# A change to a kernel

A Trainium2 kernel in Tile for eight cores. Each change is traced through the code before it is run; then its result is given, and at the end why.

## The inputs

From the reference program:

~~~python
D_MODEL = 1024
BATCH = 1
SEQ = 512
DEPTH = 2
CHUNK = 64
N_META = 16
N_HEADS_A = 8
HEAD_DIM = 64
D_A = N_HEADS_A * HEAD_DIM
N_IDX_HEADS = 8
IDX_DIM = HEAD_DIM
TOPK_MAX = 256
POOL_WINDOWS = (2, 4, 8, 16)
N_POOL_GROUPS = len(POOL_WINDOWS)
D_B = D_MODEL // 2
POOL_GROUP_DIM = D_B // N_POOL_GROUPS
Q_BLOCK = 128
ROPE_THETA = 10000.0
EPS = 1e-6
NEG_INF = -1e30
IN_WIDTHS = (D_A, HEAD_DIM, HEAD_DIM, D_A, D_B, D_B, N_IDX_HEADS * IDX_DIM, IDX_DIM, N_IDX_HEADS, 2 * D_MODEL)
D_IN = sum(IN_WIDTHS)
kernel_name = 'hybrid_dsa_pool_gated_block'
_drawn_inputs = setup_float32
def setup_float32(seed: int = 0) -> dict:
    key = jax.random.key(0)
    ks = jax.random.split(key, 12)
    def nrm(k, shape, scale):
        return scale * jax.random.normal(k, shape, jnp.float32)
    return {
        'x': nrm(ks[0], (BATCH, SEQ, D_MODEL), 1.0),
        'meta_tokens': nrm(ks[1], (N_META, D_MODEL), 1.0),
        'norm_gain': 1.0 + nrm(ks[2], (DEPTH, D_MODEL), 0.05),
        'w_in': nrm(ks[3], (DEPTH, D_MODEL, D_IN), D_MODEL ** -0.5),
        'q_norm_gain': 1.0 + nrm(ks[4], (DEPTH, HEAD_DIM), 0.05),
        'k_norm_gain': 1.0 + nrm(ks[5], (DEPTH, HEAD_DIM), 0.05),
        'pool_w': nrm(ks[6], (DEPTH, N_POOL_GROUPS, POOL_GROUP_DIM, POOL_GROUP_DIM), POOL_GROUP_DIM ** -0.5),
        'pool_b': nrm(ks[7], (DEPTH, D_B), 0.02),
        'pool_scale': 1.0 + nrm(ks[8], (DEPTH, D_B), 0.1),
        'w_branch_a': nrm(ks[9], (DEPTH, D_A, D_MODEL), D_A ** -0.5),
        'w_branch_b': nrm(ks[10], (DEPTH, D_B, D_MODEL), D_B ** -0.5),
        'w_out': nrm(ks[11], (DEPTH, D_MODEL, D_MODEL), D_MODEL ** -0.5),
    }
def setup_float32(seed=0):
    import zlib
    import numpy as np
    out = dict(_drawn_inputs(seed))
    spreads = {}
    factors = {'q_norm_gain': 8.0, 'k_norm_gain': 8.0, 'pool_b': 6.016}
    for name, (base, spread) in spreads.items():
        noise = np.random.default_rng([zlib.crc32(name.encode()), seed]).standard_normal(out[name].shape)
        drawn = base * np.exp(spread * noise) if base else spread * noise
        out[name] = jnp.asarray(drawn.astype(out[name].dtype))
    for name, factor in factors.items():
        out[name] = (out[name] * factor).astype(out[name].dtype)
    return out
def setup_inputs():
    return {k: jnp.asarray(v).astype(jnp.bfloat16) for k, v in setup_float32(0).items()}
~~~

## The kernel

This version passes the check below.

~~~python
import ml_dtypes
import numpy as np
from concourse import mybir
import concourse.bass as bass
from concourse.dve_ops import TENSOR_TENSOR_REDUCE_ADD_MAX
BF = mybir.dt.bfloat16
F16 = mybir.dt.float16
F32 = mybir.dt.float32
F32R = mybir.dt.float32r
A = mybir.AluOpType
AF = mybir.ActivationFunctionType
GROUPS = [list(range(8))]
NT = 80
EPS = 1e-6
def input_shard_spec():
    return {"x": (None, ("core_a", "core_b", "hbm"), None)}
def _core_tables():
    inv = (1.0 / (np.float32(10000.0) ** (np.arange(0, 64, 2, dtype=np.float32) / np.float32(64)))).astype(np.float32)
    tab = np.zeros((8, 128, 160 + 264), np.float32)
    for c in range(8):
        pos = np.concatenate([16 + 64 * c + np.arange(64), np.arange(16)]).astype(np.float32)
        ang = (pos[:, None] * inv[None, :]).astype(np.float32)
        cos, sin = np.cos(ang).astype(np.float32).T, np.sin(ang).astype(np.float32).T
        tab[c, :, 0:80] = np.concatenate([cos, cos, cos, cos], 0)
        tab[c, :, 80:160] = np.concatenate([sin, sin, sin, sin], 0)
        for half in range(2):
            own = (64 * np.arange(8)[:, None] + 32 * half + np.arange(32)[None, :]).reshape(-1)
            idx = np.concatenate([16 + own, 8 * half + np.arange(8)])
            vis = np.concatenate([own // 64 <= c, np.ones(8, bool)])
            tab[c, 64 * half : 64 * half + 64, 160:] = np.where(vis, -(idx * 1e-30), -1e30)[None, :]
    return tab.reshape(8 * 128, 424)
def _common_tables():
    ident = np.eye(128, dtype=np.float32)
    q = np.arange(128) % 64
    pair = (q[:, None] == q[None, :]).astype(np.float32)
    rot = np.zeros((128, 128), np.float32)
    for b in (0, 64):
        for d in range(32):
            rot[b + d + 32, b + d] = -1.0
            rot[b + d, b + d + 32] = 1.0
    rotd = np.zeros((128, 128), np.float32)
    rotd[0:64, 0:64] = rotd[0:64, 64:128] = rot[0:64, 0:64]
    sel_a, sel_b = pair.copy(), pair.copy()
    sel_a[64:], sel_b[:64] = 0.0, 0.0
    return np.concatenate([ident, sel_a, sel_b, rot, rotd], 1).astype(ml_dtypes.bfloat16)
def _pool_table():
    inv = np.zeros((4, 16), np.float32)
    for g, w in enumerate((2, 4, 8, 16)):
        inv[g] = 1.0 / np.minimum(np.arange(1, 17), w)
    return np.broadcast_to(inv.reshape(1, 64), (128, 64)).astype(np.float32)
def kernel(tc, ins, outs):
    nc = tc.nc
    ctab = nc.inline_tensor(_core_tables(), name="core_tab")
    gtab = nc.inline_tensor(_common_tables(), name="common_tab")
    itab = nc.inline_tensor(_pool_table(), name="pool_tab")
    nc.scalar.preload_act_table_set("natural_log_exp_and_others")
    pid_sp = nc.sync.partition_id()
    pid_g = nc.gpsimd.partition_id()
    with (
        tc.sbuf_pool(name="const", bufs=1) as cst,
        tc.sbuf_pool(name="wts", bufs=1) as wp2,
        tc.sbuf_pool(name="wts1", bufs=1) as wp1,
        tc.sbuf_pool(name="work", bufs=1) as wk,
        tc.sbuf_pool(name="work2", bufs=2) as wk2,
        tc.psum_pool(name="pj", bufs=8) as ppj,
    ):
        w_in = ins["w_in"]
        xr = cst.tile([NT, 1024], BF, name="xr")
        nc.sync.dma_start(out=xr[0:64, :], in_=ins["x"][0])
        nc.sync.dma_start(out=xr[64:80, :], in_=ins["meta_tokens"][:, :])
        def wsrc(l, a, b):
            return w_in[l].rearrange("(k p) n -> p k n", p=128)[:, :, a:b]
        W = [dict(), dict()]
        def load_w(l, key, gate=None):
            d = W[l]
            def hold(t):
                if gate is not None:
                    nc.gpsimd.tensor_copy(t[0:1, 0, 0:1], gate[0:1, 1, 0:1])
            if key == "I":
                t = wp2.tile([128, 8, 584], BF, name="WI")
                hold(t)
                for hf in range(2):
                    nc.sync.dma_start(out=t[:, 4 * hf : 4 * hf + 4, :], in_=wsrc(l, 2176, 2760)[:, 4 * hf : 4 * hf + 4, :])
            elif key == "Q":
                t = wp2.tile([128, 8, 640], BF, name="WQ")
                hold(t)
                nc.sync.dma_start(out=t[:], in_=wsrc(l, 0, 640))
            elif key == "G":
                t = wp2.tile([128, 8, 512], BF, name="WG")
                hold(t)
                nc.sync.dma_start(out=t[:], in_=wsrc(l, 640, 1152))
            elif key == "U":
                t = wp2.tile([128, 8, 1024], BF, name="WU")
                hold(t)
                nc.sync.dma_start(out=t[:, :, 0:512], in_=wsrc(l, 1152, 1664))
                nc.sync.dma_start(out=t[:, :, 512:1024], in_=wsrc(l, 1664, 2176))
            elif key == "M":
                t = wp1.tile([128, 8, 2048], BF, name="WM")
                hold(t)
                for hf in (1, 0):
                    nc.sync.dma_start(out=t[:, :, 1024 * hf : 1024 * hf + 1024], in_=wsrc(l, 2760 + 1024 * hf, 3784 + 1024 * hf))
            elif key == "A":
                t = wp1.tile([128, 4, 1024], BF, name="WA")
                hold(t)
                nc.sync.dma_start(out=t[:], in_=ins["w_branch_a"][l].rearrange("(k p) n -> p k n", p=128))
            elif key == "B":
                t = wp1.tile([128, 4, 1024], BF, name="WB")
                hold(t)
                nc.sync.dma_start(out=t[:], in_=ins["w_branch_b"][l].rearrange("(k p) n -> p k n", p=128))
            elif key == "O":
                t = wp1.tile([128, 8, 1024], BF, name="WO")
                hold(t)
                nc.sync.dma_start(out=t[:], in_=ins["w_out"][l].rearrange("(k p) n -> p k n", p=128))
            d[key] = t
        gb = cst.tile([128, 640], BF, name="gb")
        nc.scalar.dma_start(out=gb[:], in_=gtab[:, :])
        sv = cst.tile([40, 128], BF, name="sv")
        nc.scalar.dma_start(out=sv[0:16, :], in_=ins["norm_gain"].rearrange("l (k p) -> (l k) p", p=128))
        nc.scalar.dma_start(out=sv[16:24, :], in_=ins["pool_b"].rearrange("l (k p) -> (l k) p", p=128))
        nc.scalar.dma_start(out=sv[24:32, :], in_=ins["pool_scale"].rearrange("l (k p) -> (l k) p", p=128))
        for i, nm in enumerate(("q_norm_gain", "k_norm_gain")):
            g = ins[nm]
            r = 32 + 4 * i
            for dup_ in range(2):
                o = 64 * dup_
                nc.gpsimd.dma_start(out=sv[r : r + 2, o : o + 64], in_=g[:, :])
                nc.gpsimd.dma_start(out=sv[r + 2 : r + 4, o : o + 32], in_=g[:, 32:64])
                nc.gpsimd.dma_start(out=sv[r + 2 : r + 4, o + 32 : o + 64], in_=g[:, 0:32])
        load_w(0, "I")
        ct = cst.tile([128, 424], F32, name="ct")
        nc.sync.dma_start(out=ct[:], in_=ctab[bass.ds(pid_sp * 128, 128), :])
        load_w(0, "Q")
        pw = cst.tile([128, 8, 128], BF, name="pw")
        invt = cst.tile([128, 64], F32, name="invt")
        gf = cst.tile([128, 640], F32, name="gf")
        nc.vector.tensor_copy(gf[:], gb[:])
        idb, sel = gb[:, 0:128], (gb[:, 128:256], gb[:, 256:384])
        ident = gf[:, 0:128]
        rot = gf[:, 384:512]
        rotd = gf[0:64, 512:640]
        dup = gf[0:64, 128:256]
        invc = invt[:].rearrange("p (g t) -> p g t", g=4)
        cosT, sinT, vmask = ct[:, 0:80], ct[:, 80:160], ct[:, 160:424]
        id16 = cst.tile([128, 128], F16, name="id16")
        nc.vector.tensor_copy(id16[:], idb)
        onesr = cst.tile([128, 128], F32R, name="onesr")
        nc.vector.memset(onesr[:].bitcast(F32), 1.0 / 1024.0)
        blkr = cst.tile([128, 128], F32R, name="blkr")
        nc.vector.memset(blkr[:].bitcast(F32), 0.0)
        nc.vector.memset(blkr[0:64, 0:64].bitcast(F32), 1.0 / 64.0)
        nc.vector.memset(blkr[64:128, 64:128].bitcast(F32), 1.0 / 64.0)
        ones1 = cst.tile([128, 1], F32, name="ones1")
        nc.vector.memset(ones1[:], 1.0)
        epsc = cst.tile([128, 1], F32, name="epsc")
        nc.vector.memset(epsc[:], EPS)
        QI = cst.tile([128, 8, 128], F32, name="QI")
        nc.gpsimd.memset(QI[:], 0.0)
        QB = cst.tile([128, 4, 160], F32, name="QB")
        nc.gpsimd.memset(QB[:], 0.0)
        U = cst.tile([128, 4, 112], F32, name="U")
        nc.gpsimd.memset(U[:], 0.0)
        ps = ppj.tile([128, 8, NT], BF, name="pj", tag="pj")
        for k in range(8):
            nc.tensor.transpose(ps[:, k, :], xr[:, k * 128 : (k + 1) * 128], idb[0:NT, 0:NT])
        xT = wk2.tile([128, 8, NT], F32, name="xT")
        nc.vector.tensor_copy(xT[:], ps[:])
        ps = ppj.tile([128, 40], BF, name="pj", tag="pj")
        nc.tensor.transpose(ps[:], sv[:], idb[0:40, 0:40])
        vec = cst.tile([128, 40], F32, name="vec")
        nc.vector.tensor_copy(vec[:], ps[:])
        hps = cst.tile([128, 8], F32, name="hps")
        nc.vector.tensor_scalar(out=hps[:], in0=vec[:, 24:32], scalar1=1.0, scalar2=None, op0=A.mult)
        for l in range(2):
            last = l == 1
            Wl = W[l]
            gain = vec[:, 8 * l : 8 * l + 8]
            def bc(ap, n):
                return ap.unsqueeze(1).broadcast_to([ap.shape[0], n, ap.shape[1]])
            sq = wk.tile([128, 8, NT], F32R, name="sq", tag="LS")
            nc.scalar.activation(out=sq[:], in_=xT[:], func=AF.Square)
            xg = wk.tile([128, 8, NT], F32, name="xg", tag="t25b")
            nc.vector.tensor_tensor(out=xg[:], in0=xT[:], in1=gain.unsqueeze(2).broadcast_to([128, 8, NT]), op=A.mult)
            ps = ppj.tile([128, NT], F32, name="pj", tag="pj")
            for k in range(8):
                nc.tensor.matmul(ps[:], lhsT=onesr[:], rhs=sq[:, k, :], start=k == 0, stop=k == 7)
            rstd = wk.tile([128, NT], F32, name="rstd")
            nc.scalar.activation(out=rstd[:], in_=ps[:], func=AF.Ln, bias=epsc[:])
            nc.scalar.activation(out=rstd[:], in_=rstd[:], func=AF.Exp, scale=-0.5)
            h32 = wk.tile([128, 8, NT], F32, name="h32", tag="t25a")
            hi = wk.tile([128, 8, NT], F16, name="hi")
            lo = wk.tile([128, 8, NT], F16, name="lo")
            for hf in range(2):
                s = slice(4 * hf, 4 * hf + 4)
                nc.vector.tensor_tensor(out=h32[:, s, :], in0=xg[:, s, :], in1=bc(rstd[:], 4), op=A.mult)
                nc.scalar.copy(out=hi[:, s, :], in_=h32[:, s, :])
                nc.vector.tensor_tensor(out=lo[:, s, :], in0=h32[:, s, :], in1=hi[:, s, :], op=A.subtract)
            def proj(out, lhs, n=NT, parts=(0, 1)):
                srcs = [(hi, lo)[i] for i in parts]
                tot = 8 * len(srcs)
                i = 0
                for src in srcs:
                    for k in range(8):
                        nc.tensor.matmul(out, lhsT=lhs(k), rhs=src[:, k, 0:n], start=i == 0, stop=i == tot - 1)
                        i += 1
            def cols(Wt, a, n):
                return lambda k: Wt[:, k, a : a + n]
            WI = Wl["I"]
            def kproj(Wt, a, name):
                ps0 = ppj.tile([64, NT], F32, name="pj", tag="pj")
                proj(ps0[:], cols(Wt, a, 64))
                raw = wk.tile([64, NT], F32, name="raw" + name)
                nc.scalar.copy(out=raw[:], in_=ps0[:])
                ps = ppj.tile([128, 2, NT], F32, name="pj", tag="pj")
                nc.tensor.matmul(ps[:, 0, :], lhsT=dup, rhs=raw[:], start=True, stop=True)
                nc.tensor.matmul(ps[:, 1, :], lhsT=rotd, rhs=raw[:], start=True, stop=True)
                return ps
            ps = kproj(WI, 512, "i")
            kr = wk.tile([128, 2, NT], F32, name="kr")
            nc.vector.tensor_tensor(out=kr[:, 0, :], in0=ps[:, 0, :], in1=cosT, op=A.mult)
            nc.vector.tensor_tensor(out=kr[:, 1, :], in0=ps[:, 1, :], in1=sinT, op=A.mult)
            kir = wk.tile([128, 40], F32, name="kir")
            for hf in range(2):
                r = slice(64 * hf, 64 * hf + 64)
                for o, n, b in ((0, 32, 32 * hf), (32, 8, 64 + 8 * hf)):
                    nc.vector.tensor_tensor(out=kir[r, o : o + n], in0=kr[r, 0, b : b + n], in1=kr[r, 1, b : b + n], op=A.add)
            KI = wk.tile([128, 8, 32], F32, name="KI")
            with tc.collective(replica_groups=GROUPS, shared_outs=[KI[:]], sems=1) as cc:
                (recv,) = cc.sems
                cc.remote_dma_broadcast_einops(KI[:], kir[:, 0:32], remote_sem=recv, repeat="R p f -> S p R f")
                cc.wait_inc(recv, 16, acquire=[KI[:]])
            if l == 0:
                load_w(0, "U", gate=KI)
            ps = ppj.tile([128, 2, 4, 64], F32, name="pj", tag="pj")
            qir = wk.tile([128, 4, 64], F32, name="qir")
            for p in range(4):
                proj(ps[:, 0, p, :], cols(WI, 128 * p, 128), n=64)
            nc.scalar.copy(out=qir[:], in_=ps[:, 0])
            nc.tensor.matmul(ps[:, 1].rearrange("p a b -> p (a b)"), lhsT=rot, rhs=qir[:].rearrange("p a b -> p (a b)"), start=True, stop=True)
            qt = wk.tile([128, 2, 4, 64], F32, name="qt", tag="q1")
            nc.vector.tensor_tensor(out=qt[:, 0], in0=qir[:], in1=bc(cosT[:, 0:64], 4), op=A.mult)
            nc.vector.tensor_tensor(out=qt[:, 1], in0=ps[:, 1], in1=bc(sinT[:, 0:64], 4), op=A.mult)
            for hf in range(2):
                r = slice(64 * hf, 64 * hf + 64)
                for par in range(2):
                    i = slice(64 * par, 64 * par + 64)
                    nc.vector.tensor_tensor(out=QI[r, par::2, r], in0=qt[i, 0], in1=qt[i, 1], op=A.add)
            ps0 = ppj.tile([64, 8], F32, name="pj", tag="pj")
            for i, src in enumerate((hi, lo)):
                for k in range(8):
                    nc.tensor.matmul(ps0[:], lhsT=src[:, k, 0:64], rhs=WI[:, k, 576:584], start=i == 0 and k == 0, stop=i == 1 and k == 7)
            wrow = wk.tile([64, 8], F32, name="wrow")
            nc.scalar.copy(out=wrow[:], in_=ps0[:])
            ps = ppj.tile([128, 8], F32, name="pj", tag="pj")
            nc.tensor.matmul(ps[:], lhsT=dup, rhs=wrow[:], start=True, stop=True)
            wcol = wk.tile([128, 8], F32, name="wcol")
            nc.scalar.copy(out=wcol[:], in_=ps[:])
            R = wk.tile([128, 8, 264], F32, name="R", tag="LS")
            spm = ppj.tile([128, 8, 8], F32, name="pj", tag="pj")
            for h in range(8):
                nc.tensor.matmul(spm[:, h, :], lhsT=QI[:, h, :], rhs=kir[:, 32:40], start=True, stop=True)
            nc.scalar.activation(out=R[:, :, 256:264], in_=spm[:], func=AF.Relu)
            S = wk2.tile([128, 264], F32, name="S")
            prev = vmask
            for p in range(4):
                sp = ppj.tile([128, 2, 256], F32, name="pj", tag="pj")
                for j in range(2):
                    nc.tensor.matmul(sp[:, j, :], lhsT=QI[:, 2 * p + j, :], rhs=KI[:].rearrange("p r f -> p (r f)"), start=True, stop=True)
                if p < 3:
                    nc.scalar.activation(out=R[:, 2 * p : 2 * p + 2, 0:256], in_=sp[:], func=AF.Relu)
                else:
                    for j in range(2):
                        nc.scalar.activation(out=R[:, 6 + j, 0:256], in_=sp[:, j, :], func=AF.Relu)
                for j in range(2):
                    h = 2 * p + j
                    S = wk2.tile([128, 264], F32, name="S")
                    nc.vector.scalar_tensor_tensor(out=S[:], in0=R[:, h, :], scalar=wcol[:, h : h + 1], in1=prev, op0=A.mult, op1=A.add)
                    prev = S[:]
            NR = 11
            LN = 8 * NR
            LO = 128 - LN
            sw = wk.tile([128, 264], F32, name="sw")
            m8 = wk.tile([128, LN], F32, name="m8")
            src = S
            for r in range(NR):
                m = m8[:, 8 * r : 8 * r + 8]
                nc.vector.max(out=m, in_=src[:])
                if r < NR - 1:
                    nc.vector.match_replace(out=sw[:], in_to_replace=m, in_values=src[:], imm_value=-3e38)
                    src = sw
            m8x = wk.tile([128, LN], F32, name="m8x")
            nc.vector.tensor_copy(m8x[0:64, :], m8[64:128, :])
            nc.vector.tensor_copy(m8x[64:128, :], m8[0:64, :])
            mm = wk.tile([128, LN - LO + 1], F32, name="mm")
            thr = wk.tile([128, 4], F32, name="thr")
            nc.vector.tensor_tensor(out=mm[:], in0=m8[:, LO - 1 : LN], in1=m8x[:, LO - 1 : LN][:, ::-1], op=A.min)
            nc.vector.reduce_max(out=thr[:, 0:1], in_=mm[:], axis=mybir.AxisListType.X)
            nc.vector.tensor_tensor(out=thr[:, 1:2], in0=m8[:, LN - 1 : LN], in1=thr[:, 0:1], op=A.is_gt)
            pf = ppj.tile([1, 1], F32, name="pj", tag="pj")
            nc.tensor.matmul(pf[:], lhsT=thr[:, 1:2], rhs=ones1[:], start=True, stop=True)
            fl = wk.tile([1, 1], mybir.dt.int32, name="fl")
            nc.vector.tensor_copy(fl[:], pf[:])
            nfl = nc.vector.value_load(fl[0:1, 0:1])
            with tc.If(nfl > 0):
                g8 = wk.tile([128, 128], F32, name="g8")
                g8x = wk.tile([128, 128], F32, name="g8x")
                src = S
                for r in range(16):
                    m = g8[:, 8 * r : 8 * r + 8]
                    nc.vector.max(out=m, in_=src[:])
                    if r < 15:
                        nc.vector.match_replace(out=sw[:], in_to_replace=m, in_values=src[:], imm_value=-3e38)
                        src = sw
                nc.vector.tensor_copy(g8x[0:64, :], g8[64:128, :])
                nc.vector.tensor_copy(g8x[64:128, :], g8[0:64, :])
                nc.vector.tensor_tensor(out=sw[:, 0:127], in0=g8[:, 0:127], in1=g8x[:, 0:127][:, ::-1], op=A.min)
                nc.vector.tensor_tensor(out=sw[:, 127:128], in0=g8[:, 127:128], in1=g8x[:, 127:128], op=A.max)
                nc.vector.reduce_max(out=thr[:, 0:1], in_=sw[:, 0:128], axis=mybir.AxisListType.X)
            nc.vector.tensor_scalar(out=thr[:, 2:3], in0=thr[:, 0:1], scalar1=-1e29, scalar2=None, op0=A.max)
            m2 = wk.tile([128, 264], BF, name="m2")
            nc.vector.tensor_scalar(out=m2[:], in0=S[:], scalar1=thr[:, 2:3], scalar2=-1e30, op0=A.is_lt, op1=A.mult)
            WQ, WU = Wl["Q"], Wl["U"]
            send = wk.tile([128, 128], F32, name="send")
            send16 = send[:].bitcast(F16)
            k2 = wk.tile([128, 4, NT], F32, name="k2")
            ps = kproj(WQ, 512, "k")
            ksq = wk.tile([128, NT], F32R, name="ksq")
            nc.scalar.activation(out=ksq[:], in_=ps[:, 0, :], func=AF.Square)
            ps2 = ppj.tile([128, NT], F32, name="pj", tag="pj")
            nc.tensor.matmul(ps2[:], lhsT=blkr[:], rhs=ksq[:], start=True, stop=True)
            krs = wk.tile([128, NT], F32, name="krs")
            cs = wk.tile([128, 4, NT], F32, name="cs")
            for i in range(2):
                for j, tab in enumerate((cosT, sinT)):
                    col = 32 + 4 * i + 2 * j + l
                    nc.gpsimd.tensor_scalar(out=cs[:, 2 * i + j, :], in0=tab, scalar1=vec[:, col : col + 1], scalar2=None, op0=A.mult)
            nc.scalar.activation(out=krs[:], in_=ps2[:], func=AF.Ln, bias=epsc[:])
            nc.scalar.activation(out=krs[:], in_=krs[:], func=AF.Exp, scale=-0.5)
            nc.vector.tensor_tensor(out=k2[:, 0:2, :], in0=ps[:], in1=cs[:, 2:4, :], op=A.mult)
            nc.vector.tensor_tensor(out=k2[:, 2, :], in0=k2[:, 0, :], in1=k2[:, 1, :], op=A.add)
            nc.vector.tensor_tensor(out=k2[:, 3, :], in0=k2[:, 2, :], in1=krs[:], op=A.mult)
            nc.scalar.copy(out=send[:, 0:64], in_=k2[:, 3, 0:64])
            rest = (0,)
            ps = ppj.tile([64, NT], F32, name="pj", tag="pj")
            proj(ps[:], cols(WQ, 576, 64), parts=rest)
            vT = wk.tile([64, 16], F16, name="vT")
            nc.gpsimd.memset(send[64:128, 64:96], 0.0)
            nc.scalar.copy(out=send16[0:64, 128:192], in_=ps[:, 0:64])
            nc.scalar.copy(out=vT[:], in_=ps[:, 64:80])
            RV = wk.tile([128, 9, 128], F32, name="RV")
            RV16 = RV[:].bitcast(F16)
            ps = ppj.tile([128, 4, NT], F32, name="pj", tag="pj")
            for p in range(4):
                proj(ps[:, p, :], lambda k, p=p: WU[:, k, 128 * p : 128 * p + 128], parts=rest)
            nc.scalar.copy(out=U[:, :, 48:112], in_=ps[:, :, 0:64])
            nc.scalar.copy(out=U[:, :, 16:32], in_=ps[:, :, 64:80])
            nc.scalar.copy(out=send16[:, 192:256].rearrange("p (g t) -> p g t", g=4), in_=ps[:, :, 48:64])
            mu = wk.tile([128, 4, 16], F16, name="mu")
            with tc.collective(replica_groups=GROUPS, shared_outs=[RV[:, 1:9, :]], sems=1) as cc:
                (recv,) = cc.sems
                cc.remote_dma_broadcast_einops(RV[:, 1:9, :], send[:], remote_sem=recv, repeat="R p f -> S p R f")
                cc.wait_inc(recv, 16, acquire=[RV[:, 1:9, :]])
            nc.scalar.copy(out=RV16[:, 0, 192:256].rearrange("p (g t) -> p g t", g=4), in_=ps[:, :, 64:80])
            nc.gpsimd.tensor_copy(U[:, :, 32:48], RV16[:, bass.ds(pid_g, 1), 192:256].rearrange("p o (g t) -> p (o g) t", g=4))
            if l == 0:
                nc.sync.dma_start(out=pw[:], in_=ins["pool_w"].rearrange("l g c d -> c (l g) d"))
                nc.sync.dma_start(out=invt[:], in_=itab[:, :])
                load_w(0, "G", gate=RV)
                load_w(0, "B")
                load_w(0, "M")
                load_w(0, "A")
                load_w(0, "O")
                load_w(1, "I")
                load_w(1, "Q")
                load_w(1, "U")
                load_w(1, "G")
            psq = ppj.tile([128, 4, NT], F32, name="pj", tag="pj")
            for p in range(4):
                proj(psq[:, p, :], lambda k, p=p: WQ[:, k, 128 * p : 128 * p + 128])
            qsq = wk.tile([128, 4, NT], F32R, name="qsq")
            nc.scalar.activation(out=qsq[:], in_=psq[:], func=AF.Square)
            q1 = wk.tile([128, 3, 4, NT], F32, name="q1")
            nc.vector.tensor_tensor(out=q1[:, 0], in0=psq[:], in1=bc(cs[:, 0, :], 4), op=A.mult)
            qraw = wk.tile([128, 4, NT], F32, name="qraw")
            nc.scalar.copy(out=qraw[:], in_=psq[:])
            psr = ppj.tile([128, 4, NT], F32, name="pj", tag="pj")
            nc.tensor.matmul(psr[:].rearrange("p a b -> p (a b)"), lhsT=rot, rhs=qraw[:].rearrange("p a b -> p (a b)"), start=True, stop=True)
            nc.vector.tensor_tensor(out=q1[:, 1], in0=psr[:], in1=bc(cs[:, 1, :], 4), op=A.mult)
            ps2 = ppj.tile([128, 4, NT], F32, name="pj", tag="pj")
            nc.tensor.matmul(ps2[:].rearrange("p a b -> p (a b)"), lhsT=blkr[:], rhs=qsq[:].rearrange("p a b -> p (a b)"), start=True, stop=True)
            qrs = wk.tile([128, 4, NT], F32, name="qrs")
            nc.scalar.activation(out=qrs[:], in_=ps2[:], func=AF.Ln, bias=epsc[:])
            nc.scalar.activation(out=qrs[:], in_=qrs[:], func=AF.Exp, scale=-0.5)
            nc.gpsimd.tensor_tensor(out=q1[:, 2], in0=q1[:, 0], in1=q1[:, 1], op=A.add)
            for h in range(2):
                r = slice(64 * h, 64 * h + 64)
                nc.gpsimd.tensor_tensor(out=QB[r, :, 64 * h : 64 * h + 64], in0=q1[r, 2, :, 0:64], in1=qrs[r, :, 0:64], op=A.mult)
                if not last:
                    nc.gpsimd.tensor_tensor(out=QB[r, :, 128 + 16 * h : 144 + 16 * h], in0=q1[r, 2, :, 64:80], in1=qrs[r, :, 64:80], op=A.mult)
            psv = ppj.tile([128, 5, 64], F16, name="pj", tag="pj")
            V = wk.tile([128, 5, 64], F16, name="V")
            vs = wk.tile([64, 8, 64], F16, name="vs")
            nc.scalar.copy(out=vs[:], in_=RV16[0:64, 1:9, 128:192])
            for t in range(4):
                nc.tensor.transpose(psv[:, t, :], vs[:, 2 * t : 2 * t + 2, :].rearrange("p a b -> p (a b)"), id16[0:64, 0:64])
            nc.tensor.transpose(psv[0:16, 4, :], vT[0:64, :], id16[0:64, 0:64])
            nc.scalar.copy(out=V[:, 0:4, :], in_=psv[:, 0:4, :])
            nc.scalar.copy(out=V[0:16, 4, :], in_=psv[0:16, 4, :])
            LS = wk.tile([128, 4, 528], F32, name="LS")
            lpm = ppj.tile([128, 4, 16], F32, name="pj", tag="pj")
            for p in range(4):
                lp = ppj.tile([128, 512], F32, name="pj", tag="pj")
                qw = QB[:, p, 0:128]
                nc.tensor.matmul(lp[:], lhsT=qw, rhs=RV[:, 1:9, 0:64], start=True, stop=True)
                nc.tensor.matmul(lpm[:, p, :], lhsT=qw, rhs=k2[:, 3, 64:80], start=True, stop=True)
                nc.scalar.copy(out=LS[:, p, 0:512], in_=lp[:])
            nc.scalar.copy(out=LS[:, :, 512:528], in_=lpm[:])
            def sigmoid(out, src):
                nc.scalar.activation(out=out, in_=src, func=AF.Exp, scale=-1.0)
                nc.scalar.activation(out=out, in_=out, func=AF.Ln, bias=1.0)
                nc.scalar.activation(out=out, in_=out, func=AF.Exp, scale=-1.0)
            nt = 64 if last else NT
            def gate(key, off):
                ps = ppj.tile([128, 4, NT], F32, name="pj", tag="pj")
                for p in range(4):
                    proj(ps[:, p, 0:nt], lambda k: Wl[key][:, k, off + 128 * p : off + 128 * p + 128], n=nt, parts=rest)
                th = wk.tile([128, 4, NT], F32, name="th", tag="th")
                sigmoid(th[:, :, 0:nt], ps[:, :, 0:nt])
                sg = wk.tile([128, 4, NT], F32, name="sg" + key)
                nc.vector.tensor_tensor(out=sg[:, :, 0:nt], in0=ps[:, :, 0:nt], in1=th[:, :, 0:nt], op=A.mult)
                return sg
            sgb = gate("U", 512)
            sga = gate("G", 0)
            a1 = wk.tile([128, 4, 112], F32, name="a1")
            a2 = wk.tile([128, 3, 112], F32, name="a2")
            a3 = wk.tile([128, 2, 112], F32, name="a3")
            a4 = wk.tile([128, 1, 112], F32, name="a4")
            gp = nc.gpsimd
            gp.tensor_tensor(out=a1[:, :, 1:112], in0=U[:, :, 1:112], in1=U[:, :, 0:111], op=A.add)
            gp.tensor_tensor(out=a2[:, :, 3:112], in0=a1[:, 1:4, 3:112], in1=a1[:, 1:4, 1:110], op=A.add)
            gp.tensor_tensor(out=a3[:, :, 7:112], in0=a2[:, 1:3, 7:112], in1=a2[:, 1:3, 3:108], op=A.add)
            gp.tensor_tensor(out=a4[:, :, 15:112], in0=a3[:, 1:2, 15:112], in1=a3[:, 1:2, 7:104], op=A.add)
            pm = wk.tile([128, 4, NT], F32, name="pm")
            for g, t in enumerate((a1, a2, a3, a4)):
                gp.tensor_scalar(out=pm[:, g, 0:64], in0=t[:, 0, 48:112], scalar1=0.5 / (1 << g), scalar2=None, op0=A.mult)
                gp.tensor_tensor(out=pm[:, g, 64:80], in0=t[:, 0, 16:32], in1=invc[:, g, :], op=A.mult)
            pooled = wk.tile([128, 4, NT], F16, name="pooled")
            gp.tensor_tensor(out=pooled[:, :, 0:64], in0=pm[:, :, 0:64], in1=U[:, :, 48:112], op=A.subtract)
            gp.tensor_tensor(out=pooled[:, :, 64:80], in0=pm[:, :, 64:80], in1=U[:, :, 16:32], op=A.subtract)
            ps = ppj.tile([128, 4, NT], F32, name="pj", tag="pj")
            for g in range(4):
                nc.tensor.matmul(ps[:, g, :], lhsT=pw[:, 4 * l + g, :], rhs=pooled[:, g, :], start=True, stop=True)
            mx = wk.tile([128, 4, NT], F32, name="mx")
            for g in range(4):
                nc.vector.tensor_scalar(out=mx[:, g, :], in0=ps[:, g, :], scalar1=vec[:, 16 + 4 * l + g : 17 + 4 * l + g], scalar2=hps[:, 4 * l + g : 4 * l + g + 1], op0=A.add, op1=A.mult)
            zb = wk.tile([128, 4, NT], F16, name="zb")
            gp.tensor_tensor(out=zb[:, :, 0:nt], in0=mx[:, :, 0:nt], in1=sgb[:, :, 0:nt], op=A.mult)
            tg = wk.tile([128, 16, NT], F32, name="tg")
            def merge(fs):
                for f0 in fs:
                    ps = ppj.tile([128, 4, NT], F32, name="pj", tag="pj")
                    for j in range(4):
                        proj(ps[:, j, 0:nt], lambda k: Wl["M"][:, k, 128 * (f0 + j) : 128 * (f0 + j) + 128], n=nt, parts=rest)
                    sigmoid(tg[:, f0 : f0 + 4, 0:nt], ps[:, :, 0:nt])
            merge((8, 12, 0, 4))
            zb2 = wk.tile([128, 8, NT], F32, name="zb2", tag="t25b")
            for hf in range(2):
                ps = ppj.tile([128, 4, NT], F32, name="pj", tag="pj")
                for j in range(4):
                    f = 4 * hf + j
                    for k in range(4):
                        nc.tensor.matmul(ps[:, j, 0:nt], lhsT=Wl["B"][:, k, 128 * f : 128 * f + 128], rhs=zb[:, k, 0:nt], start=k == 0, stop=k == 3)
                nc.vector.tensor_tensor(out=zb2[:, 4 * hf : 4 * hf + 4, 0:nt], in0=ps[:, :, 0:nt], in1=tg[:, 8 + 4 * hf : 12 + 4 * hf, 0:nt], op=A.mult)
            if last:
                xrow = wk.tile([64, 1024], F32, name="xrow", tag="q1")
                for hf in range(2):
                    ps = ppj.tile([64, 4, 128], F32, name="pj", tag="pj")
                    for j in range(4):
                        nc.tensor.transpose(ps[:, j, :], xT[:, 4 * hf + j, 0:64], ident)
                    nc.scalar.copy(out=xrow[:, 512 * hf : 512 * hf + 512], in_=ps[:].rearrange("p a b -> p (a b)"))
            MF = ppj.tile([128, 512], F32, name="pj", tag="pj")
            mfm = ppj.tile([128, 16], F32, name="pj", tag="pj")
            for hf in range(2):
                nc.tensor.matmul(MF[:].rearrange("p (r h f) -> p r h f", r=8, h=2)[:, :, hf, :], lhsT=sel[hf], rhs=m2[:, 0:256].rearrange("p (r f) -> p r f", r=8), start=True, stop=True)
                nc.tensor.matmul(mfm[:, 8 * hf : 8 * hf + 8], lhsT=sel[hf], rhs=m2[:, 256:264], start=True, stop=True)
            madd = wk.tile([128, 528], F32, name="madd")
            nc.scalar.copy(out=madd[:, 0:512], in_=MF[:])
            nc.vector.tensor_copy(madd[:, 512:528], mfm[:])
            po = ppj.tile([128, 4, NT], F32, name="pj", tag="pj")
            mq = None
            if not last:
                pm_ = ppj.tile([128, 16], F32, name="pj", tag="pj")
                for p in range(4):
                    qw = QB[:, p, 128:160]
                    nc.tensor.matmul(pm_[32 * p : 32 * p + 32, :], lhsT=qw, rhs=k2[:, 3, 64:80], start=True, stop=True, tile_position=(0, 32 * p))
                st = wk.tile([128, 4], F32, name="mst")
                nc.vector.reduce_max(out=st[:, 0:1], in_=pm_[:], axis=mybir.AxisListType.X)
                nc.vector.tensor_scalar(out=st[:, 1:2], in0=st[:, 0:1], scalar1=-0.125, scalar2=None, op0=A.mult)
                Pm = wk.tile([128, 16], F16, name="Pm")
                nc.scalar.activation(out=Pm[:], in_=pm_[:], func=AF.Exp, scale=0.125, bias=st[:, 1:2], accum_out=st[:, 2:3])
                nc.vector.reciprocal(out=st[:, 3:4], in_=st[:, 2:3])
                dm = wk.tile([128, 128], F16, name="dm")
                nc.vector.tensor_scalar(out=dm[:], in0=id16[:], scalar1=st[:, 3:4], scalar2=None, op0=A.mult)
                pst = ppj.tile([16, 128], F32, name="pj", tag="pj")
                nc.tensor.matmul(pst[:], lhsT=Pm[:], rhs=dm[:], start=True, stop=True)
                PmT = wk.tile([16, 4, 2, 16], F16, name="PmT")
                nc.scalar.copy(out=PmT[:].rearrange("p a b c -> p (a b c)"), in_=pst[:])
                for h in range(2):
                    nc.tensor.matmul(po[64 * h : 64 * h + 64, :, 64:80], lhsT=V[0:16, 4, :], rhs=PmT[:, :, h, :], start=True, stop=True, skip_group_check=True)
            for p in range(4):
                st = wk2.tile([128, 4], F32, name="st")
                Lm = wk2.tile([128, 528], F32, name="Lm")
                nc.vector.custom_op(TENSOR_TENSOR_REDUCE_ADD_MAX, out=Lm[:], in0=LS[:, p, :], in1=madd[:], s0=-3e38, s1=1.0, accum_out=st[:, 0:1])
                nc.vector.tensor_scalar(out=st[:, 1:2], in0=st[:, 0:1], scalar1=-0.125, scalar2=None, op0=A.mult)
                P = wk2.tile([128, 528], F16, name="P")
                nc.scalar.activation(out=P[:], in_=Lm[:], func=AF.Exp, scale=0.125, bias=st[:, 1:2], accum_out=st[:, 2:3])
                nc.vector.reciprocal(out=st[:, 3:4], in_=st[:, 2:3])
                dg = wk2.tile([128, 128], F16, name="dg")
                nc.vector.tensor_scalar(out=dg[:], in0=id16[:], scalar1=st[:, 3:4], scalar2=None, op0=A.mult)
                pt = ppj.tile([128, 4, 128], F32, name="pj", tag="pj")
                ptm = ppj.tile([16, 128], F32, name="pj", tag="pj")
                for t in range(4):
                    nc.tensor.matmul(pt[:, t, :], lhsT=P[:, 128 * t : 128 * t + 128], rhs=dg[:], start=True, stop=True, skip_group_check=True)
                nc.tensor.matmul(ptm[:], lhsT=P[:, 512:528], rhs=dg[:], start=True, stop=True)
                PT = wk2.tile([128, 5, 2, 64], F16, name="PT")
                nc.vector.tensor_copy(PT[:, 0:4].rearrange("p a b c -> p a (b c)"), pt[:])
                nc.scalar.copy(out=PT[0:16, 4].rearrange("p b c -> p (b c)"), in_=ptm[:])
                for h in range(2):
                    o = po[64 * h : 64 * h + 64, p, 0:64]
                    for t in range(4):
                        nc.tensor.matmul(o, lhsT=V[:, t, :], rhs=PT[:, t, h, :], start=t == 0, stop=False, skip_group_check=True)
                    nc.tensor.matmul(o, lhsT=V[0:16, 4, :], rhs=PT[0:16, 4, h, :], start=False, stop=True, skip_group_check=True)
            za = wk.tile([128, 4, NT], F16, name="za")
            nc.vector.scalar_tensor_tensor(out=za[:, :, 0:nt], in0=sga[:, :, 0:nt], scalar=1.0, in1=po[:, :, 0:nt], op0=A.mult, op1=A.mult)
            z = wk.tile([128, 8, NT], F16, name="z")
            za2 = wk.tile([128, 8, NT], F32, name="za2", tag="t25a")
            for hf in range(2):
                ps = ppj.tile([128, 4, NT], F32, name="pj", tag="pj")
                for j in range(4):
                    f = 4 * hf + j
                    for k in range(4):
                        nc.tensor.matmul(ps[:, j, 0:nt], lhsT=Wl["A"][:, k, 128 * f : 128 * f + 128], rhs=za[:, k, 0:nt], start=k == 0, stop=k == 3)
                s = slice(4 * hf, 4 * hf + 4)
                nc.vector.tensor_tensor(out=za2[:, s, 0:nt], in0=ps[:, :, 0:nt], in1=tg[:, s, 0:nt], op=A.mult)
                nc.vector.tensor_tensor(out=z[:, s, 0:nt], in0=za2[:, s, 0:nt], in1=zb2[:, s, 0:nt], op=A.add)
            if not last:
                xn = wk2.tile([128, 8, NT], F32, name="xT")
                for hf in range(2):
                    ps = ppj.tile([128, 4, NT], F32, name="pj", tag="pj")
                    for j in range(4):
                        f = 4 * hf + j
                        for k in range(8):
                            nc.tensor.matmul(ps[:, j, :], lhsT=Wl["O"][:, k, 128 * f : 128 * f + 128], rhs=z[:, k, :], start=k == 0, stop=k == 7)
                    s = slice(4 * hf, 4 * hf + 4)
                    nc.vector.scalar_tensor_tensor(out=xn[:, s, :], in0=ps[:], scalar=1.0, in1=xT[:, s, :], op0=A.mult, op1=A.add)
                xT = xn
                for key in ("M", "A", "B", "O"):
                    load_w(1, key)
            else:
                ofull = wp1.tile([64, 2, 8, 512], BF, name="ofull", tag="WM")
                ob = wk.tile([64, 2, 512], BF, name="ob")
                dst = outs[0][0].rearrange("(r p) f -> p r f", p=64)
                for hf in range(2):
                    ps = ppj.tile([64, 512], F32, name="pj", tag="pj")
                    for k in range(8):
                        nc.tensor.matmul(ps[:], lhsT=z[:, k, 0:64], rhs=Wl["O"][:, k, 512 * hf : 512 * hf + 512], start=k == 0, stop=k == 7)
                    nc.vector.scalar_tensor_tensor(out=ob[:, hf, :], in0=ps[:], scalar=1.0, in1=xrow[:, 512 * hf : 512 * hf + 512], op0=A.mult, op1=A.add)
                    with tc.collective(replica_groups=GROUPS, shared_outs=[ofull[:, hf]], sems=1) as cc:
                        (recv,) = cc.sems
                        cc.remote_dma_broadcast_einops(ofull[:, hf], ob[:, hf, :], remote_sem=recv, repeat="R p f -> S p R f")
                        cc.wait_inc(recv, 16, acquire=[ofull[:, hf]])
                    nc.sync.dma_start(out=dst[:, :, 512 * hf : 512 * hf + 512], in_=ofull[:, hf])
~~~

## The check

Each version is built for the chip and then run in the instruction-level simulator with its race detector on. The run must end, and the outputs must be finite and agree with the reference within bounds. A version can fail by a data race, a semaphore race, a deadlock, NaN or inf, wrong values, a read of memory that it has not written, or a refusal by the build. The simulator fills memory that was never written with NaN and refuses most reads of bytes that still belong to an earlier tile. Tile gives a tile its slot at its first write; tiles of one tag take their slots in the order in which the code first writes them, while other ready work may be reordered; a deadlock over slots is found when the kernel is built.

## Change 1, to the kernel above

~~~diff
--- before.py
+++ after.py
@@ -112,21 +112,22 @@
                 hold(t)
                 nc.sync.dma_start(out=t[:], in_=ins["w_out"][l].rearrange("(k p) n -> p k n", p=128))
             d[key] = t
+        sv0 = cst.tile([16, 128], BF, name="sv0")
+        nc.sync.dma_start(out=sv0[:], in_=ins["norm_gain"].rearrange("l (k p) -> (l k) p", p=128))
         gb = cst.tile([128, 640], BF, name="gb")
         nc.scalar.dma_start(out=gb[:], in_=gtab[:, :])
-        sv = cst.tile([40, 128], BF, name="sv")
-        nc.scalar.dma_start(out=sv[0:16, :], in_=ins["norm_gain"].rearrange("l (k p) -> (l k) p", p=128))
-        nc.scalar.dma_start(out=sv[16:24, :], in_=ins["pool_b"].rearrange("l (k p) -> (l k) p", p=128))
-        nc.scalar.dma_start(out=sv[24:32, :], in_=ins["pool_scale"].rearrange("l (k p) -> (l k) p", p=128))
+        load_w(0, "I")
+        sv = cst.tile([24, 128], BF, name="sv")
+        nc.scalar.dma_start(out=sv[0:8, :], in_=ins["pool_b"].rearrange("l (k p) -> (l k) p", p=128))
+        nc.scalar.dma_start(out=sv[8:16, :], in_=ins["pool_scale"].rearrange("l (k p) -> (l k) p", p=128))
         for i, nm in enumerate(("q_norm_gain", "k_norm_gain")):
             g = ins[nm]
-            r = 32 + 4 * i
+            r = 16 + 4 * i
             for dup_ in range(2):
                 o = 64 * dup_
-                nc.gpsimd.dma_start(out=sv[r : r + 2, o : o + 64], in_=g[:, :])
-                nc.gpsimd.dma_start(out=sv[r + 2 : r + 4, o : o + 32], in_=g[:, 32:64])
-                nc.gpsimd.dma_start(out=sv[r + 2 : r + 4, o + 32 : o + 64], in_=g[:, 0:32])
-        load_w(0, "I")
+                nc.scalar.dma_start(out=sv[r : r + 2, o : o + 64], in_=g[:, :])
+                nc.scalar.dma_start(out=sv[r + 2 : r + 4, o : o + 32], in_=g[:, 32:64])
+                nc.scalar.dma_start(out=sv[r + 2 : r + 4, o + 32 : o + 64], in_=g[:, 0:32])
         ct = cst.tile([128, 424], F32, name="ct")
         nc.sync.dma_start(out=ct[:], in_=ctab[bass.ds(pid_sp * 128, 128), :])
         load_w(0, "Q")
@@ -164,12 +165,11 @@
             nc.tensor.transpose(ps[:, k, :], xr[:, k * 128 : (k + 1) * 128], idb[0:NT, 0:NT])
         xT = wk2.tile([128, 8, NT], F32, name="xT")
         nc.vector.tensor_copy(xT[:], ps[:])
-        ps = ppj.tile([128, 40], BF, name="pj", tag="pj")
-        nc.tensor.transpose(ps[:], sv[:], idb[0:40, 0:40])
         vec = cst.tile([128, 40], F32, name="vec")
-        nc.vector.tensor_copy(vec[:], ps[:])
-        hps = cst.tile([128, 8], F32, name="hps")
-        nc.vector.tensor_scalar(out=hps[:], in0=vec[:, 24:32], scalar1=1.0, scalar2=None, op0=A.mult)
+        for o, n, t in ((0, 16, sv0), (16, 24, sv)):
+            ps = ppj.tile([128, n], BF, name="pj", tag="pj")
+            nc.tensor.transpose(ps[:], t[:], idb[0:n, 0:n])
+            nc.vector.tensor_copy(vec[:, o : o + n], ps[:])
         for l in range(2):
             last = l == 1
             Wl = W[l]
@@ -254,70 +254,6 @@
             nc.tensor.matmul(ps[:], lhsT=dup, rhs=wrow[:], start=True, stop=True)
             wcol = wk.tile([128, 8], F32, name="wcol")
             nc.scalar.copy(out=wcol[:], in_=ps[:])
-            R = wk.tile([128, 8, 264], F32, name="R", tag="LS")
-            spm = ppj.tile([128, 8, 8], F32, name="pj", tag="pj")
-            for h in range(8):
-                nc.tensor.matmul(spm[:, h, :], lhsT=QI[:, h, :], rhs=kir[:, 32:40], start=True, stop=True)
-            nc.scalar.activation(out=R[:, :, 256:264], in_=spm[:], func=AF.Relu)
-            S = wk2.tile([128, 264], F32, name="S")
-            prev = vmask
-            for p in range(4):
-                sp = ppj.tile([128, 2, 256], F32, name="pj", tag="pj")
-                for j in range(2):
-                    nc.tensor.matmul(sp[:, j, :], lhsT=QI[:, 2 * p + j, :], rhs=KI[:].rearrange("p r f -> p (r f)"), start=True, stop=True)
-                if p < 3:
-                    nc.scalar.activation(out=R[:, 2 * p : 2 * p + 2, 0:256], in_=sp[:], func=AF.Relu)
-                else:
-                    for j in range(2):
-                        nc.scalar.activation(out=R[:, 6 + j, 0:256], in_=sp[:, j, :], func=AF.Relu)
-                for j in range(2):
-                    h = 2 * p + j
-                    S = wk2.tile([128, 264], F32, name="S")
-                    nc.vector.scalar_tensor_tensor(out=S[:], in0=R[:, h, :], scalar=wcol[:, h : h + 1], in1=prev, op0=A.mult, op1=A.add)
-                    prev = S[:]
-            NR = 11
-            LN = 8 * NR
-            LO = 128 - LN
-            sw = wk.tile([128, 264], F32, name="sw")
-            m8 = wk.tile([128, LN], F32, name="m8")
-            src = S
-            for r in range(NR):
-                m = m8[:, 8 * r : 8 * r + 8]
-                nc.vector.max(out=m, in_=src[:])
-                if r < NR - 1:
-                    nc.vector.match_replace(out=sw[:], in_to_replace=m, in_values=src[:], imm_value=-3e38)
-                    src = sw
-            m8x = wk.tile([128, LN], F32, name="m8x")
-            nc.vector.tensor_copy(m8x[0:64, :], m8[64:128, :])
-            nc.vector.tensor_copy(m8x[64:128, :], m8[0:64, :])
-            mm = wk.tile([128, LN - LO + 1], F32, name="mm")
-            thr = wk.tile([128, 4], F32, name="thr")
-            nc.vector.tensor_tensor(out=mm[:], in0=m8[:, LO - 1 : LN], in1=m8x[:, LO - 1 : LN][:, ::-1], op=A.min)
-            nc.vector.reduce_max(out=thr[:, 0:1], in_=mm[:], axis=mybir.AxisListType.X)
-            nc.vector.tensor_tensor(out=thr[:, 1:2], in0=m8[:, LN - 1 : LN], in1=thr[:, 0:1], op=A.is_gt)
-            pf = ppj.tile([1, 1], F32, name="pj", tag="pj")
-            nc.tensor.matmul(pf[:], lhsT=thr[:, 1:2], rhs=ones1[:], start=True, stop=True)
-            fl = wk.tile([1, 1], mybir.dt.int32, name="fl")
-            nc.vector.tensor_copy(fl[:], pf[:])
-            nfl = nc.vector.value_load(fl[0:1, 0:1])
-            with tc.If(nfl > 0):
-                g8 = wk.tile([128, 128], F32, name="g8")
-                g8x = wk.tile([128, 128], F32, name="g8x")
-                src = S
-                for r in range(16):
-                    m = g8[:, 8 * r : 8 * r + 8]
-                    nc.vector.max(out=m, in_=src[:])
-                    if r < 15:
-                        nc.vector.match_replace(out=sw[:], in_to_replace=m, in_values=src[:], imm_value=-3e38)
-                        src = sw
-                nc.vector.tensor_copy(g8x[0:64, :], g8[64:128, :])
-                nc.vector.tensor_copy(g8x[64:128, :], g8[0:64, :])
-                nc.vector.tensor_tensor(out=sw[:, 0:127], in0=g8[:, 0:127], in1=g8x[:, 0:127][:, ::-1], op=A.min)
-                nc.vector.tensor_tensor(out=sw[:, 127:128], in0=g8[:, 127:128], in1=g8x[:, 127:128], op=A.max)
-                nc.vector.reduce_max(out=thr[:, 0:1], in_=sw[:, 0:128], axis=mybir.AxisListType.X)
-            nc.vector.tensor_scalar(out=thr[:, 2:3], in0=thr[:, 0:1], scalar1=-1e29, scalar2=None, op0=A.max)
-            m2 = wk.tile([128, 264], BF, name="m2")
-            nc.vector.tensor_scalar(out=m2[:], in0=S[:], scalar1=thr[:, 2:3], scalar2=-1e30, op0=A.is_lt, op1=A.mult)
             WQ, WU = Wl["Q"], Wl["U"]
             send = wk.tile([128, 128], F32, name="send")
             send16 = send[:].bitcast(F16)
@@ -430,6 +366,71 @@
                 return sg
             sgb = gate("U", 512)
             sga = gate("G", 0)
+            with tc.high_priority():
+                R = wk.tile([128, 8, 264], F32, name="R", tag="LS")
+                spm = ppj.tile([128, 8, 8], F32, name="pj", tag="pj")
+                for h in range(8):
+                    nc.tensor.matmul(spm[:, h, :], lhsT=QI[:, h, :], rhs=kir[:, 32:40], start=True, stop=True)
+                nc.scalar.activation(out=R[:, :, 256:264], in_=spm[:], func=AF.Relu)
+                S = wk2.tile([128, 264], F32, name="S")
+                prev = vmask
+                for p in range(4):
+                    sp = ppj.tile([128, 2, 256], F32, name="pj", tag="pj")
+                    for j in range(2):
+                        nc.tensor.matmul(sp[:, j, :], lhsT=QI[:, 2 * p + j, :], rhs=KI[:].rearrange("p r f -> p (r f)"), start=True, stop=True)
+                    if p < 3:
+                        nc.scalar.activation(out=R[:, 2 * p : 2 * p + 2, 0:256], in_=sp[:], func=AF.Relu)
+                    else:
+                        for j in range(2):
+                            nc.scalar.activation(out=R[:, 6 + j, 0:256], in_=sp[:, j, :], func=AF.Relu)
+                    for j in range(2):
+                        h = 2 * p + j
+                        S = wk2.tile([128, 264], F32, name="S")
+                        nc.vector.scalar_tensor_tensor(out=S[:], in0=R[:, h, :], scalar=wcol[:, h : h + 1], in1=prev, op0=A.mult, op1=A.add)
+                        prev = S[:]
+                NR = 11
+                LN = 8 * NR
+                LO = 128 - LN
+                sw = wk.tile([128, 264], F32, name="sw")
+                m8 = wk.tile([128, LN], F32, name="m8")
+                src = S
+                for r in range(NR):
+                    m = m8[:, 8 * r : 8 * r + 8]
+                    nc.vector.max(out=m, in_=src[:])
+                    if r < NR - 1:
+                        nc.vector.match_replace(out=sw[:], in_to_replace=m, in_values=src[:], imm_value=-3e38)
+                        src = sw
+                m8x = wk.tile([128, LN], F32, name="m8x")
+                nc.vector.tensor_copy(m8x[0:64, :], m8[64:128, :])
+                nc.vector.tensor_copy(m8x[64:128, :], m8[0:64, :])
+                mm = wk.tile([128, LN - LO + 1], F32, name="mm")
+                thr = wk.tile([128, 4], F32, name="thr")
+                nc.vector.tensor_tensor(out=mm[:], in0=m8[:, LO - 1 : LN], in1=m8x[:, LO - 1 : LN][:, ::-1], op=A.min)
+                nc.vector.reduce_max(out=thr[:, 0:1], in_=mm[:], axis=mybir.AxisListType.X)
+                nc.vector.tensor_tensor(out=thr[:, 1:2], in0=m8[:, LN - 1 : LN], in1=thr[:, 0:1], op=A.is_gt)
+                pf = ppj.tile([1, 1], F32, name="pj", tag="pj")
+                nc.tensor.matmul(pf[:], lhsT=thr[:, 1:2], rhs=ones1[:], start=True, stop=True)
+                fl = wk.tile([1, 1], mybir.dt.int32, name="fl")
+                nc.vector.tensor_copy(fl[:], pf[:])
+            nfl = nc.vector.value_load(fl[0:1, 0:1])
+            with tc.If(nfl > 0):
+                g8 = wk.tile([128, 128], F32, name="g8")
+                g8x = wk.tile([128, 128], F32, name="g8x")
+                src = S
+                for r in range(16):
+                    m = g8[:, 8 * r : 8 * r + 8]
+                    nc.vector.max(out=m, in_=src[:])
+                    if r < 15:
+                        nc.vector.match_replace(out=sw[:], in_to_replace=m, in_values=src[:], imm_value=-3e38)
+                        src = sw
+                nc.vector.tensor_copy(g8x[0:64, :], g8[64:128, :])
+                nc.vector.tensor_copy(g8x[64:128, :], g8[0:64, :])
+                nc.vector.tensor_tensor(out=sw[:, 0:127], in0=g8[:, 0:127], in1=g8x[:, 0:127][:, ::-1], op=A.min)
+                nc.vector.tensor_tensor(out=sw[:, 127:128], in0=g8[:, 127:128], in1=g8x[:, 127:128], op=A.max)
+                nc.vector.reduce_max(out=thr[:, 0:1], in_=sw[:, 0:128], axis=mybir.AxisListType.X)
+            nc.vector.tensor_scalar(out=thr[:, 2:3], in0=thr[:, 0:1], scalar1=-1e29, scalar2=None, op0=A.max)
+            m2 = wk.tile([128, 264], BF, name="m2")
+            nc.vector.tensor_scalar(out=m2[:], in0=S[:], scalar1=thr[:, 2:3], scalar2=-1e30, op0=A.is_lt, op1=A.mult)
             a1 = wk.tile([128, 4, 112], F32, name="a1")
             a2 = wk.tile([128, 3, 112], F32, name="a2")
             a3 = wk.tile([128, 2, 112], F32, name="a3")
@@ -451,7 +452,7 @@
                 nc.tensor.matmul(ps[:, g, :], lhsT=pw[:, 4 * l + g, :], rhs=pooled[:, g, :], start=True, stop=True)
             mx = wk.tile([128, 4, NT], F32, name="mx")
             for g in range(4):
-                nc.vector.tensor_scalar(out=mx[:, g, :], in0=ps[:, g, :], scalar1=vec[:, 16 + 4 * l + g : 17 + 4 * l + g], scalar2=hps[:, 4 * l + g : 4 * l + g + 1], op0=A.add, op1=A.mult)
+                nc.vector.tensor_scalar(out=mx[:, g, :], in0=ps[:, g, :], scalar1=vec[:, 16 + 4 * l + g : 17 + 4 * l + g], scalar2=vec[:, 24 + 4 * l + g : 25 + 4 * l + g], op0=A.add, op1=A.mult)
             zb = wk.tile([128, 4, NT], F16, name="zb")
             gp.tensor_tensor(out=zb[:, :, 0:nt], in0=mx[:, :, 0:nt], in1=sgb[:, :, 0:nt], op=A.mult)
             tg = wk.tile([128, 16, NT], F32, name="tg")
~~~

### Trace

1. The diff, hunk by hunk.
   - Hunk 1: adds `sv0` [16,128] BF in `cst`, filled from `norm_gain` on the sync queue. `sv` shrinks to [24,128]. `load_w(0, "I")` moves up. The twelve q/k gain DMAs go from the gpsimd queue to the scalar queue, with `r = 16 + 4 * i`.
   - Hunk 2: one transpose of [40,128] becomes two, [16,128] and [24,128], into `vec[:, 0:16]` and `vec[:, 16:40]`. `hps` is removed.
   - Hunks 3 and 4: the scoring and threshold block (`R`, `spm`, `S`, `sp`, `sw`, `m8`, `m8x`, `mm`, `thr`, `pf`, `fl`, the `tc.If`, `m2`) moves from just after `wcol` to just after `sga = gate("G", 0)`. The part through `fl` sits under `tc.high_priority()`. Tags touched include `LS` in `wk` (bufs=1), `S` in `wk2` (bufs=2), `pj` in PSUM (8 slots).
   - Hunk 5: `scalar2` of `mx` reads `vec[:, 24 + 4 * l + g : 25 + 4 * l + g]` in place of `hps`.

2. Does each `vec` column still hold the same vector? `sv0` rows 0..15 go to columns 0..15, which `gain = vec[:, 8 * l : 8 * l + 8]` reads (0..7 for l=0, 8..15 for l=1). `sv` rows 0..7 (`pool_b`) go to 16..23 and rows 8..15 (`pool_scale`) to 24..31. For i=0, r=16: rows 16,17 are the q gain and rows 18,19 the swapped q gain, giving columns 32..35. For i=1, r=20: columns 36..39. The reader is `col = 32 + 4 * i + 2 * j + l`, so i=1, j=1, l=1 gives 39, the last column. All 24 rows are written: row pair r has both halves from `o` = 0 and 64, and pair r+2 has four pieces of 32. The mapping is unchanged.

3. Are the two transposes legal? For `sv0`, `in` is [16,128], the identity `idb[0:16, 0:16]` and the output [128,16] BF. For `sv` the sizes are 24, 24 and [128,24]. A transpose writes the input dtype to PSUM, and the Trainium skill says 2-byte transposes write pairs of slots: even counts with unit step, starting on a 4-byte boundary, land in place. 16 and 24 are even, and each output starts its own `pj` tile. Closed.

4. Is `vec` legal as both scalars of `mx`? Both are [128,1] F32 operands, so they share a dtype, and `hps` was only `vec[:, 24:32]` times 1.0. For l=1, g=3 the column is 24+4+3 = 31, inside `pool_scale`. The DMAs moved to the scalar queue are plain BF-to-BF copies with no cast, which that queue can issue. `load_w(0, "I")` comes after `def load_w`, with no gate. Closed. In space, `sv0` adds 256 bytes per partition and `hps` gives back 32 before padding; growth is small.

5. Does each name the moved block reads exist and keep its bytes at the new place? `QI`, `kir`, `KI` and `wcol` are written earlier in the iteration. Nothing between the old and new place writes them: the K, V, U and Q projections write `k2`, `send`, `RV`, `U`, `QB`, `V` and `LS`. `vmask` and `ones1` are constants. `m2` is next read by `rhs=m2[:, 0:256]`, after the new place. The names `ps`, `src` and `p` are rebound; `ps` is reassigned for the pool matmul before its next use, and `proj` has its own `src`. No value is lost.

6. Which tiles share the slot of `R`? `sq = wk.tile([128, 8, NT], F32R, name="sq", tag="LS")` and `R = wk.tile([128, 8, 264], F32, name="R", tag="LS")` name the tag. `LS = wk.tile([128, 4, 528], F32, name="LS")` names none, so its tag defaults to `LS`, its variable name and its `name` alike. `wk` has `bufs=1`, so the three share one slot of 8*264*4 = 4*528*4 = 8448 bytes.

7. What was the order before the change? In one iteration: `sq`, then `R`, then `LS`. The last read of `R` is the eighth `scalar_tensor_tensor` into `S`, which depends on nothing from `LS`. `LS` then took the slot, and its readers came in the last `for p in range(4)` loop. The next iteration's `sq` took it after the four `custom_op` reads.

8. What is the order after it? `sq` is first written by the `Square`; its last readers are the eight `onesr` matmuls, so it frees. Next in code order is `LS`: `nc.scalar.copy(out=LS[:, p, 0:512], in_=lp[:])` at p=0 is its first write and takes the slot. Only after `gate("U", 512)` and `gate("G", 0)` comes the first write of `R`, `nc.scalar.activation(out=R[:, :, 256:264], in_=spm[:], func=AF.Relu)`. So `R` needs the slot of `LS` released.

9. When is `LS` released? Its readers are `nc.vector.custom_op(TENSOR_TENSOR_REDUCE_ADD_MAX, out=Lm[:], in0=LS[:, p, :], in1=madd[:], ...)` for p = 0, 1, 2, 3. The last, p=3, must finish. Each also reads `madd`.

10. What does `madd` need? `madd[:, 0:512]` is copied from `MF`, whose matmul reads `m2[:, 0:256]`. `m2` compares `S[:]` against `thr[:, 2:3]`. The final `S` comes from `in0=R[:, h, :]` at h=7 through the chain of `prev`, and `thr` comes from `m8`, made from `S`. So every read of `LS` waits for all of `R`.

11. The loop closes: the first write of `R` waits for release of `LS`; that release waits for `custom_op` at p=0..3; they wait for `madd`, `MF`, `m2`, `S` and `R`. With one slot there is no second buffer to break it. It arises at l=0 already.

12. Can `tc.high_priority()` lift `R` ahead of `LS`? Its inputs `QI`, `kir` and `KI` are ready earlier, so other work might be hoisted. But tiles of one tag are first written in the order the code writes them, so `R` stays behind `LS` whatever its priority. The suspicion does not close.

13. The remaining places, briefly. `S` has two slots and each step reads only the previous one, so the rotation proceeds once `R` exists. The `spm`, `sp` and `pf` tiles are ordinary short holders of `pj` slots; `sp` and `spm` would be held by the stuck `Relu` writes, a consequence of step 11. `value_load` and the `tc.If` follow `fl` as before. The collectives keep their lines and semaphores.

14. Weighing: the gain packing, transposes and scalar operands hold up. The slot cycle between `LS` and `R` is certain on every schedule and is met in the first iteration, when the kernel is built, before any value can be produced. The forecast is a deadlock over the single `LS` slot.

Verdict before the run: it deadlocks (chance of passing: 3 in 100).

### Result

The version deadlocked.

~~~text
concourse.bass_interp.DeadlockException: Deadlock detected!
Tile WM_1256 (needed by I-1257, InstDMACopy from kernel.py::101) is waiting for a slot of tag 'WM' (without tag= or offset=, a tile's tag is its name) of pool 'wts1' (bufs=1); all of that tag's slots are held by WM_453.
Tile WA_1259 (needed by I-1260, InstDMACopy from kernel.py::105) is waiting for a slot of tag 'WA' (without tag= or offset=, a tile's tag is its name) of pool 'wts1' (bufs=1); all of that tag's slots are held by WA_456.
Tile WB_1261 (needed by I-1262, InstDMACopy from kernel.py::109) is waiting for a slot of tag 'WB' (without tag= or offset=, a tile's tag is its name) of pool 'wts1' (bufs=1); all of that tag's slots are held by WB_451.
Tile WO_1263 (needed by I-1264, InstDMACopy from kernel.py::113) is waiting for a slot of tag 'WO' (without tag= or offset=, a tile's tag is its name) of pool 'wts1' (bufs=1); all of that tag's slots are held by WO_458.
Tile R_662 (needed by I-672, InstActivation from kernel.py::374) is waiting for a slot of tag 'LS' of pool 'work' (bufs=1); all of that tag's slots are held by LS_565.
If the tiles on a line above must be live at the same time, raise bufs= for their tag or give some of them another tag.
Core 0, ins I-679, InstTensorScalarPtr from kernel.py::389 deadlocked waiting for instruction I-672, InstActivation from kernel.py::374 to complete in instruction I-679
Core 0, ins I-679, InstTensorScalarPtr from kernel.py::389 deadlocked waiting for instruction I-677, InstActivation from kernel.py::382 to complete in instruction I-679
Core 0, ins I-681, InstTensorScalarPtr from kernel.py::389 deadlocked waiting for instruction I-672, InstActivation from kernel.py::374 to complete in instruction I-681
Core 0, ins I-681, InstTensorScalarPtr from kernel.py::389 deadlocked waiting for instruction I-677, InstActivation from kernel.py::382 to complete in instruction I-681
[cut]
~~~

## Trying a fix

Steps 8 to 12 found this fault: R_662, needed by I-672, is the scores' tile, and LS_565 holds tag 'LS'. A repair can take R off that tag. A second 8448-byte slot hardly fits; head pairs, 2112 bytes each, fit the later-written Lm's two slots.

~~~diff
--- before.py
+++ after.py
@@ -368,24 +368,24 @@
             sga = gate("G", 0)
             with tc.high_priority():
-                R = wk.tile([128, 8, 264], F32, name="R", tag="LS")
                 spm = ppj.tile([128, 8, 8], F32, name="pj", tag="pj")
                 for h in range(8):
                     nc.tensor.matmul(spm[:, h, :], lhsT=QI[:, h, :], rhs=kir[:, 32:40], start=True, stop=True)
-                nc.scalar.activation(out=R[:, :, 256:264], in_=spm[:], func=AF.Relu)
                 S = wk2.tile([128, 264], F32, name="S")
                 prev = vmask
                 for p in range(4):
+                    R = wk2.tile([128, 2, 264], F32, name="R", tag="Lm")
+                    nc.scalar.activation(out=R[:, :, 256:264], in_=spm[:, 2 * p : 2 * p + 2, :], func=AF.Relu)
                     sp = ppj.tile([128, 2, 256], F32, name="pj", tag="pj")
                     for j in range(2):
                         nc.tensor.matmul(sp[:, j, :], lhsT=QI[:, 2 * p + j, :], rhs=KI[:].rearrange("p r f -> p (r f)"), start=True, stop=True)
                     if p < 3:
-                        nc.scalar.activation(out=R[:, 2 * p : 2 * p + 2, 0:256], in_=sp[:], func=AF.Relu)
+                        nc.scalar.activation(out=R[:, :, 0:256], in_=sp[:], func=AF.Relu)
                     else:
                         for j in range(2):
-                            nc.scalar.activation(out=R[:, 6 + j, 0:256], in_=sp[:, j, :], func=AF.Relu)
+                            nc.scalar.activation(out=R[:, j, 0:256], in_=sp[:, j, :], func=AF.Relu)
                     for j in range(2):
                         h = 2 * p + j
                         S = wk2.tile([128, 264], F32, name="S")
-                        nc.vector.scalar_tensor_tensor(out=S[:], in0=R[:, h, :], scalar=wcol[:, h : h + 1], in1=prev, op0=A.mult, op1=A.add)
+                        nc.vector.scalar_tensor_tensor(out=S[:], in0=R[:, j, :], scalar=wcol[:, h : h + 1], in1=prev, op0=A.mult, op1=A.add)
                         prev = S[:]
                 NR = 11
~~~

Each pair's R is fully written and then freed by its two additions into S, so four pairs rotate through two slots before any Lm is written, and none waits for LS. Lm keeps its 2112 bytes per slot, so space does not grow. The spm tile now stays live over four pairs, one of eight PSUM slots. The weight-tile waits look like consequences; a second fault hidden behind this deadlock remains the main risk. Chance of passing: 88 in 100.

The patched version passed the check.

The pass confirms that the scores can be built while `LS` keeps its slot, and that no second fault stopped the check; it was not run on a chip. The patch cures the fault and keeps the move. It gives up the single eight-head buffer: the third pair waits for the first to be read. "before any Lm is written" holds for layer 0 only; in layer 1 the pairs reuse slots that layer 0's `Lm` tiles held.

## Why change 1 failed

Where a tag has one slot, its tiles must not form a chain in which a use of the earlier tile depends on the later tile. The rule follows from tiles of one tag being first written in code order. Before the change `R` stood ahead of `LS`, and its last read, the eighth step into `S`, needed nothing from `LS`, so the slot passed on freely.

On a chip. The build stops while the instructions are being ordered, so no program exists and nothing reaches a chip.

The trace in hindsight. The forecast was right. Steps 6 and 8 to 11 decided it, and they hold. Step 12 ruled out rescue by `tc.high_priority()` from the first-write order, and the result bears it out, since the earlier tile in code order held the slot. Step 5 lists `ps` among the rebound names, but the moved block never assigns `ps`; nothing turned on it. Step 13 treated the `pj` holders as a consequence; the printed message names no `pj` tile, and the patched version passed with that tag unchanged. The gain packing of steps 2 to 4 stayed in the patched version, which supports them.

To carry over. When a block is moved past the first write of another tile, list every tile on its tags, counting a tile without `tag=` under its name. With one slot, check that no use of the earlier tile depends on the later tile; with more slots, check that the tiles holding them do not all wait for the later tile.
